# A change to a kernel

A Trainium2 kernel in raw Bass. Each change is traced through the code before it is run; then its result is given, and at the end why.

## The inputs

From the reference program:

~~~python
D_MODEL = 1024
BATCH = 1
SEQ = 1024
DEPTH = 2
CHUNK = 64
N_META = 16
N_HEADS_A = 8
HEAD_DIM = 64
D_A = N_HEADS_A * HEAD_DIM
N_IDX_HEADS = 8
IDX_DIM = HEAD_DIM
TOPK_MAX = 256
POOL_WINDOWS = (2, 4, 8, 16)
N_POOL_GROUPS = len(POOL_WINDOWS)
D_B = D_MODEL // 2
POOL_GROUP_DIM = D_B // N_POOL_GROUPS
Q_BLOCK = 128
ROPE_THETA = 10000.0
EPS = 1e-6
NEG_INF = -1e30
IN_WIDTHS = (D_A, HEAD_DIM, HEAD_DIM, D_A, D_B, D_B, N_IDX_HEADS * IDX_DIM, IDX_DIM, N_IDX_HEADS, 2 * D_MODEL)
D_IN = sum(IN_WIDTHS)
DEPTH_2 = 1
GRID_W = 64
NA_HEADS = 8
NA_KH_MAX = 8
NA_KW = 16
NA_WIDTH = NA_HEADS * HEAD_DIM
SWA_Q_HEADS = 8
SWA_KV_HEADS = 2
SWA_WINDOW = 128
SWA_BLOCK = 128
SWA_Q_WIDTH = SWA_Q_HEADS * HEAD_DIM
SWA_KV_WIDTH = SWA_KV_HEADS * HEAD_DIM
ROPE_THETA_2 = 500000.0
ROPE_DIM = HEAD_DIM // 4
D_FF = 4 * D_MODEL
IN_WIDTH = 3 * NA_WIDTH + SWA_Q_WIDTH + 2 * SWA_KV_WIDTH + 2 * D_MODEL
DEEPNORM_ALPHA = (2.0 * DEPTH_2) ** 0.25
LN_EPS = 1e-5
MASK_VALUE = -1e30
def setup_inputs(seed=0):
    out = dict(first_inputs(seed))
    for name, value in second_inputs(seed + 1).items():
        if name != "x":
            out[name + "_2"] = value
    return out
def setup_inputs(seed=0):
    import zlib
    import numpy as np
    out = dict(_drawn_inputs(seed))
    spreads = {}
    factors = {'meta_tokens': 3.588,
     'q_norm_gain': 8.0,
     'k_norm_gain': 8.0,
     'pool_b': 6.192,
     'ln0_b_2': 2.797,
     'b_in_2': 8.0,
     'na_rpb_2': 8.0,
     'swa_sink_2': 8.0,
     'w_branch_na_2': 3.879,
     'w_branch_swa_2': 4.924,
     'w_out_2': 3.046,
     'b_out_2': 3.352,
     'ln1_b_2': 2.782,
     'b_ff1_2': 7.003,
     'b_ff2_2': 3.33,
     'ln2_b_2': 2.794}
    for name, (base, spread) in spreads.items():
        noise = np.random.default_rng([zlib.crc32(name.encode()), seed]).standard_normal(out[name].shape)
        drawn = base * np.exp(spread * noise) if base else spread * noise
        out[name] = jnp.asarray(drawn.astype(out[name].dtype))
    for name, factor in factors.items():
        out[name] = (out[name] * factor).astype(out[name].dtype)
    return out
~~~

## The kernel

This version passes the check below. Parts that the changes do not touch are left out, as marked.

~~~python
from contextlib import ExitStack
import numpy as np
import concourse.bass as bass
from concourse import mybir
F32 = mybir.dt.float32
F32R = mybir.dt.float32r
ALU = mybir.AluOpType
ACT = mybir.ActivationFunctionType
AX = mybir.AxisListType
P = 128
D = 1024
KC = D // P
# ... lines 13 to 45 left out
PASSES, STEPS, UNITS = 7, 7, 28
LAST_UNIT = PASSES * UNITS - 1
# ... lines 48 to 61 left out
COUNTS_ON = dict(unit="projected", weight_rounded="weight_hi", weight_split="weight_lo", rows_hi="normed_hi",
                 rows_lo="normed_lo_dve", sums_made="bias_step", bank_read="residual", bank_read_act="raw_copied",
# ... lines 64 to 67 left out
class Signals:
# ... lines 69 to 83 left out
    def dma(self, name, *key):
        return self.inc(name, *key, by=16)
    def at(self, name, *key):
        if self.known is not None:
            return self.sem(name), self.known[(name, *key)]
        return self.sem(name), 1
def program(nc, a, known):
    ctx = ExitStack()
    with ctx:
        S = Signals(ctx, nc, known)
# ... lines 94 to 127 left out
        X = sb("X", [P, KC, TP])
# ... lines 129 to 166 left out
        weight_quads, row_split, stage = [wr0, wr1, wr2, wr3, wr4, wr5], [rows_split0, rows_split1], [stage0, stage1]
# ... lines 168 to 203 left out
        split_d = dram("split_scratch", [STEPS, P, 2 * 4 * BANK])
# ... lines 205 to 308 left out
        def split_stored(s):
            return (f"split_out{s % 2}", s)
# ... lines 311 to 314 left out
        def rows_there(s, k):
            if rows_from_store(s):
                return (f"rows_in{s % 2}", s)
            return ("rows_lo", s, next(end for _, end in row_parts(s) if end > k) - 1)
# ... lines 319 to 485 left out
        def _(sp):
            sp.dma_start(ident[:], a["c_ident"]).then_inc(*S.dma("identity"))
# ... lines 488 to 496 left out
                      (b_o[:, 1, :], a["b_ff2_2"][0].rearrange("(k p) -> p k", p=P)),
                      (sink[:, 0, :], bass.AP(a["swa_sink_2"].tensor, 0, [[0, P], [1, HEADS]]))]
            for i, name in enumerate(("ln0", "ln1", "ln2")):
                for dst, part in ((ln_g, "g"), (ln_b, "b")):
                    src = a[f"{name}_{part}_2"]
                    src = src if i == 0 else src[0]
                    consts.append((dst[:, i, :], src.rearrange("(k p) -> p k", p=P)))
            for half in range(2):
                for which, name in enumerate(("q_norm_gain", "k_norm_gain")[0:2 - half]):
                    consts.append((qk_gain[half * HD:(half + 1) * HD, :, which], a[name].rearrange("l d -> d l")))
            def constants_in(group, some):
                for i in some:
                    sp.dma_start(consts[i][0], consts[i][1], allow_slow_non_contiguous=True).then_inc(*S.dma("constants", i))
            def constants_landed(group, last):
                sp.wait_ge(*S.at("constants", last))
                sp.nop().then_inc(*S.inc("constants_here", group))
            def rpb_pad():
                n_rpb = HEADS * 15 * 31
                flat = lambda ap: ap.rearrange("(a n) -> a n", a=1)
                for i, (dst, src) in enumerate(((flat(rpb_d[0:RPB_PAD]), a["c_swmask"][0:1, 0:RPB_PAD]),
                                                (flat(rpb_d[RPB_PAD + n_rpb:]), a["c_swmask"][0:1, 0:RPB_PAD]),
                                                (rpb_d[RPB_PAD:RPB_PAD + n_rpb].rearrange("(a n) -> a n", a=8),
                                                 a["na_rpb_2"][0].rearrange("h i j -> h (i j)")))):
                    sp.dma_start(dst, src).then_inc(*S.dma("rpb_pad", i))
            def skewed_bands(some):
                sp.wait_ge(*S.at("rpb_pad", 2))
                for h, g in some:
                    first = RPB_PAD + (15 * h - 8) * 31 + STRIP * g + STRIP - 1
                    src = bass.AP(rpb_d.tensor, first, [[31, 2 * ROWS - 1], [-1, STRIP], [1, STRIP]])
                    sp.dma_start(band_d[h, :, g].rearrange("w i n -> i w n"), src).then_inc(*S.dma("bands", "skewed", h, g))
            def strip_bands(some):
                sp.wait_ge(*S.at("bands", "skewed", HEADS - 1, 2))
                for h, g in some:
                    src = bass.AP(band_d.tensor, band_d[h, 0, g, ROWS - 1].offset,
                                  [[3 * (2 * ROWS - 1) * STRIP, STRIP], [-STRIP, ROWS], [1, P]])
                    sp.dma_start(strip_d[h, :, :, g].rearrange("r w n -> w r n"), src).then_inc(*S.dma("bands", "strips", h, g))
            tables = [(h, g) for h in range(HEADS) for g in range(3)]
            band_steps = {nload[("ya", 0, 1)]: lambda: (rpb_pad(), skewed_bands(tables), strip_bands(tables))}
            def quad_in(q, name, *waits):
                for w in waits:
# ... lines 537 to 546 stand in the diff
                    sp.wait_ge(*S.at(*split_stored(s % STEPS)))
                    sp.dma_start(row_split[s % 2][:].bitcast(F32).rearrange("p h k n -> p (h k n)"), split_d[s % STEPS])\
                        .then_inc(*S.dma(f"rows_in{s % 2}", s))
# ... lines 550 to 562 stand in the diff
                        elif j == 4:
                            quad_in(q + 1, "A22", ("weight_split", first + 19))
                    if q == PASSES - 1 and j == 5:
                        for n in (before_passes, before_passes + 1):
                            sp.wait_ge(*S.at("weight_split", first + 23))
                            sp.dma_start(raw_of(n).rearrange("p (k n) -> p k n", k=KC), loads[n][1])\
                                .then_inc(*S.dma(f"weights_last{n % 2}", n))
            constants_in(0, range(2))
            for n, (job, src, cols, rows) in enumerate(loads[:before_passes]):
                if n == RAW:
                    constants_landed(0, 1)
                    constants_in(1, range(2, len(consts)))
                    constants_landed(1, len(consts) - 1)
                if n >= RAW:
                    sp.wait_ge(*S.at("weight_lo", n - RAW))
                sp.dma_start(raw[:, n % RAW, :].rearrange("p (k n) -> p k n", k=KC)[:, 0:rows, 0:cols], src)\
                    .then_inc(*S.dma(f"weights{n % RAW}", n))
                if n in band_steps:
                    band_steps[n]()
                if job == ("out2", 3):
                    quad_in(0, "A11", ("projected", ("y2", 7)))
                    quad_in(0, "A12")
                if job == ("out2", 5):
                    quad_in(0, "A21")
                    quad_in(0, "A22")
            for q in range(PASSES):
                pass_transfers(q)
            for n in range(before_passes + 2, len(loads)):
                sp.wait_ge(*S.at("weight_lo", n - 2))
                sp.dma_start(raw_of(n).rearrange("p (k n) -> p k n", k=KC), loads[n][1])\
                    .then_inc(*S.dma(f"weights_last{n % 2}", n))
            for t in range(NQ):
                sp.wait_ge(*S.at("scaled", 2, t))
                if t >= 4:
                    sp.wait_ge(*S.at(f"output{t % 4}", t - 4))
                sp.dma_start(a["out"][0, t * P:(t + 1) * P, :], final_rows(t)).then_inc(*S.dma(f"output{t % 4}", t))
            for t in range(NQ - 4, NQ):
                sp.wait_ge(*S.at(f"output{t % 4}", t))
        @block.tensor
        def _(pe):
# ... lines 603 to 879 left out
            def norm_users(key, jobs, emptied_by):
                for n, job in enumerate(jobs):
# ... lines 882 to 884 left out
                    elif n == 1 and key != ("rms", 1):
# ... lines 886 to 940 left out
            for l in range(DEPTH):
# ... lines 942 to 955 left out
                for c in range(5):
                    if c in (2, 3):
                        project(("q", l, c), hi_lo(H), pieces1, [("raw_copied", "q", l, c)])
                    elif c == 4:
# ... lines 960 to 1046 left out
            for c in range(4):
# ... lines 1048 to 1053 left out
                def before_na(k):
                    if k in (0, 1):
                        part_of(("nav", c), [6 + k])
                    elif k == 2:
                        turn_values("nav", c, 2)
                    elif k == 3:
# ... lines 1060 to 1097 left out
            def unit(n):
# ... lines 1099 to 1103 left out
                w, x = wring[:, n % RING], row_split[s % 2]
# ... lines 1105 to 1110 left out
                mm.then_inc(*S.inc("unit", n))
            for n in range(LAST_UNIT + 1):
                unit(n)
                if n == 2:
                    mean_square(("ln", 1), 1)
            free[0] = [emptied(LAST_UNIT - 3 + i) for i in range(4)]
            free[1] = [emptied(LAST_UNIT - 11 + i) for i in range(4)]
# ... lines 1118 to 1146 left out
            def final_pair(g, waits):
                for e in waits:
                    pe.wait_ge(*S.at(*e))
                for i in range(2):
                    t = 2 * g + i
                    cols = slice(t * P, (t + 1) * P)
                    sums = (final_sum[:, cols], X[:, 6, cols], X[:, 7, cols])
                    for n, part in enumerate(sums):
# ... lines 1155 to 1191 left out
        def weight_hi(act, n):
            if n < len(loads):
                job, _, cols, rows = loads[n]
                if n in (before_passes, before_passes + 1):
                    act.wait_ge(*S.at("unit", LAST_UNIT - 4 if n == before_passes else LAST_UNIT))
                elif n >= 2:
# ... lines 1198 to 1237 left out
        def act_attention_a(act, l, between):
# ... lines 1239 to 1243 left out
            def split_out(j):
                act.wait_ge(*S.at("gated", "a", l, j))
                cols = cols_a(j)
                act.activation(QS[:, 0:HEADS:2, cols], gated_a[:, slot_a(j), :, 0:cols.stop - cols.start], ACT.Copy)\
                    .then_inc(*S.inc("attn_hi", l, j))
            for k in range(N + 8):
# ... lines 1250 to 1266 left out
                if k >= 8 and units[k - 8]["h"] == HEADS - 1:
                    split_out(units[k - 8]["j"])
# ... lines 1269 to 1275 left out
            split_out(-1)
# ... lines 1277 to 1290 left out
        def _(act):
# ... lines 1292 to 1295 left out
            def unit_hi(n):
                if n > LAST_UNIT:
                    return
                q, j, i = unit_of(n)
                if n >= RING:
                    act.wait_ge(*S.at("unit", n - RING))
                elif n < 2:
# ... lines 1303 to 1310 left out
            def root(key, rows=slice(0, P), cols=slice(0, TP)):
                sq, rt, y = chain_temps(key)
                rt, sq, y = rt[rows, cols], sq[rows, cols], y[rows, cols]
                if from_sums(key):
                    sums, banks = mean_square_of(key)
                    i = 1 if key[0] == "ln" else 0
                    act.wait_ge(*S.at("mean_square", *key))
                    act.activation(in_banks(rt, banks), sums, ACT.Ln, bias=eps[:, i:i + 1])\
# ... lines 1319 to 1339 left out
            for l in range(DEPTH):
# ... lines 1341 to 1394 left out
                def take_q(c):
# ... lines 1396 to 1400 left out
                    elif c == 3:
# ... lines 1402 to 1438 left out
                def take_qi(c):
# ... lines 1440 to 1442 left out
                    elif c == 1:
# ... lines 1444 to 1448 left out
                def gate_a(c, slot, wait):
                    if c == 0:
# ... lines 1451 to 1453 left out
                        act.dma_start(sg_d[c], tm[:, slot, :]).then_inc(*S.dma(f"gate_out{c % 2}", "a", l, c))
# ... lines 1455 to 1460 left out
                    act.dma_start(sg_d[c], tm[:, slot, :]).then_inc(*S.dma(f"gate_out{c % 2}", "a", l, c))
# ... lines 1462 to 1471 left out
                for c in range(4):
                    for at, (hh, j) in enumerate(index_order(c)):
# ... lines 1474 to 1481 left out
                        elif at == 2:
                            after(("qi", l, c + 1) if c < 3 else ("gatea", l, 0))
                        if (hh, j) != ROT:
# ... lines 1485 to 1488 left out
                            elif nrelu == 0:
# ... lines 1490 to 1524 left out
                for m in range(8):
# ... lines 1526 to 1534 left out
                    elif m == 0:
# ... lines 1536 to 1539 left out
                for m in range(7):
# ... lines 1541 to 1545 left out
                    act.dma_start(ga_d[m], tm[:, m % 2, :]).then_inc(*S.dma(f"ma_out{m % 2}", l, m))
                    after(("ma", l, m))
                def keep_last_gate(k):
                    if k == 2:
# ... lines 1550 to 1553 left out
                        act.wait_ge(*S.at("gate_kept", "ma", l))
                        act.dma_start(ga_d[7], tm[:, 1, :]).then_inc(*S.dma("ma_out1", l, 7))
                    elif k == 4:
                        after(("ma", l, 7))
                act_attention_a(act, l, keep_last_gate)
                for m in range(8):
                    if m == 7:
                        act.wait_ge(*S.at("mix_in1", "b", l, 7))
                        act.activation(tm[:, 1, :], tm[:, 1, :], ACT.Sigmoid).then_inc(*S.inc("late_sigmoid", "ma", l))
                    act.wait_ge(*S.at("projected", ("ya", l, m)))
                    after(("ya", l, m))
                    split_hi("mix_hi", (l, m), H[:, 0, m, :], tm[:, m % 2, :], [("mixed", l, m)])
            def act_post(n):
                q, j, i = unit_of(n)
                bank = unit_bank(n)
                if j == 0 and q not in (3, 5):
                    act.wait_ge(*S.at("unit", n))
                    if q % 2 == 0:
                        to = hid[(1, 0)][:, i, :]
                        if q:
                            act.wait_ge(*S.at("made_rows", q - 1, 4))
                    else:
                        to = kept_v[:, i // 2, i % 2 * BANK:(i % 2 + 1) * BANK]
                        act.wait_ge(*S.at("scaled", 1, 1, KC - 1))
                    act.activation(to, bank, ACT.Copy).then_inc(*S.inc("bank_read_act", n))
                elif j == 1 and q % 2 == 0:
                    act.wait_ge(*S.at("unit", n))
                    if q:
                        act.wait_ge(*S.at("made_rows", q - 1, 5))
                    x, b = hid[(0, 0)][:, i, :], 4 * q + i
                    act.activation(x, bank, ACT.Relu, bias=b_ff1[:, b:b + 1]).then_inc(*S.inc("bank_read_act", n))
                    act.wait_ge(*S.at("bank_read_act", n))
                    act.activation(x, x, ACT.Square).then_inc(*S.inc("hidden_ready_act", q, 0, 0, i))
            def act_square(n):
                q, j, i = unit_of(n)
                if q % 2 or j < 4:
                    return
                a_half, t = ((1, 0), (1, 1), (0, 1))[j - 4]
                x = hid[(a_half, t)][:, i, :]
                act.wait_ge(*S.at("bank_read", n))
# ... lines 1594 to 1599 stand in the diff
                q, j = divmod(s, STEPS)
                src, landed = step_rows(q, j)
                for w in [made(q, j, first)] if s == 2 else landed:
                    act.wait_ge(*S.at(*w))
                act.wait_ge(*S.at("unit", 4 * (s - 1) - 1))
                if s < STEPS + 2:
                    act.wait_ge(*S.at(*split_stored(s - 2)))
                act.activation(row_split[s % 2][:, 0, first:end, :], src[:, first:end, :], ACT.Copy)\
                    .then_inc(*S.inc("rows_hi", s, end - 1))
            def last_rounded(n):
                q, j, i = unit_of(n)
                if q != PASSES - 1 or j not in (1, 4, 5, 6):
                    return
                a_half, t = {1: (0, 0), 4: (1, 0), 5: (1, 1), 6: (0, 1)}[j]
                act.wait_ge(*S.at("hidden_ready_act", q, a_half, t, i))
                act.wait_ge(*S.at("weight_split", UNITS * q + {1: -1, 4: 11, 5: 15, 6: 19}[j]))
                act.activation(last_hi[(a_half, t)][:, i, :], hid[(a_half, t)][:, i, :], ACT.Copy)\
                    .then_inc(*S.inc("last_rounded", a_half, t, i))
            def ln(i, jobs):
                key = ("ln", i)
                def finish(h, chunks=range(KC)):
                    for c in chunks:
                        x = norm_x(key, c, h)
                        act.wait_ge(*S.at("scaled", i, h, c))
                        act.activation(x, x, ACT.Identity, bias=ln_b[:, i, c:c + 1]).then_inc(*S.inc("ln_normed", i, h, c))
                        if i == 0:
                            split_hi("normed_hi", ("ln", i, h, c), H[:, 0, c, norm_cols(key, h)], x, [ln_normed(i, h, c)])
                        elif h == 0:
                            if c == 4:
                                act.wait_ge(*S.at("projected", ("out2", 7)))
                            split_hi("normed_hi", ("ln", i, h, c), row_split[c // 4][:, 0, c % 4, :], x, [ln_normed(i, h, c)])
                act.preload_act_table_set(LOG_AND_EXP)
                for c in range(KC):
                    square(key, 0, c, ("centered", i, 0, c))
                if i == 1:
                    for n in range(4):
                        unit_hi(n)
                    root((*key, 0), cols=norm_cols(key, 0))
                    finish(0, range(4))
                    for c in range(KC):
                        square(key, 1, c, ("centered", i, 1, c))
                    unit_hi(4)
                    unit_hi(5)
                    act_post(0)
# ... lines 1644 to 1653 stand in the diff
                            rows_hi(2, k - 1, k)
                        unit_hi(8 + k)
                    rows_hi(2, 3, 4)
                    return
                after(jobs[0])
                root((*key, 0), cols=norm_cols(key, 0))
                finish(0)
                for c in range(KC):
                    square(key, 1, c, ("centered", i, 1, c))
                after(jobs[1])
                root((*key, 1), cols=norm_cols(key, 1))
                finish(1)
            for c in range(6):
                act.wait_ge(*S.at("residual", DEPTH - 1, c))
                after(("out", DEPTH - 1, c))
            ln(0, [("out", DEPTH - 1, 6), ("out", DEPTH - 1, 7)])
            def gate_m2(m, slot, wait):
                act.wait_ge(*S.at("projected", ("m2", m)))
                act.wait_ge(*S.at(*wait))
                if m == 0:
                    after(("m2", m))
                act.activation(tm[:, slot, 0:SEQ], ps2(psum_of[("m2", m)]), ACT.Sigmoid,
                               bias=b_in2[:, MG2 // P + m:MG2 // P + m + 1]).then_inc(*S.inc("m2_sigmoid", m))
                act.wait_ge(*S.at("m2_sigmoid", m))
                act.dma_start((ga_d if m < 8 else gb_d)[m % 8][:, 0:SEQ], tm[:, slot, 0:SEQ])\
                    .then_inc(*S.dma(f"m2_out{slot}", m))
                if m:
                    after(("m2", m))
            for m in range(M2_FIRST):
                gate_m2(m, m % 2, (f"m2_out{m % 2}", m - 2) if m >= 2 else ("scaled", 0, 1, KC - 1))
            def biased(what, c, col, slot, name, waits):
                act.wait_ge(*S.at("projected", (what, c)))
                for w in waits:
                    act.wait_ge(*S.at(*w))
                to, of = tm[:, slot, 0:SEQ], ps2(psum_of[(what, c)])
                if what in ("nak", "naq", "nav"):
                    to, of = by_strips(to), by_rows(of)
                act.activation(to, of, ACT.Identity,
                               bias=b_in2[:, col // P + c:col // P + c + 1]).then_inc(*S.inc(name, what, c))
                after((what, c))
# ... lines 1694 to 1713 left out
            for c in range(4):
# ... lines 1715 to 1719 left out
                def values_of(k):
                    if k == 2:
                        biased("nav", c, NAV0, (c + 1) % 2, "v_biased", store_free(c, "n"))
                    elif k == 3:
# ... lines 1724 to 1728 left out
            for c in range(4):
# ... lines 1730 to 1733 left out
                for m in M2_BEFORE[c]:
# ... lines 1735 to 1740 left out
                    act.dma_start(gb_d[m - 8][:, 0:SEQ], kept[:, m % 2, :]).then_inc(*S.dma(f"m2_out{m % 2}", m))
                    after(("m2", m))
                def split_branch(k):
                    if k >= 4 and k % 2 == 0 and (k - 4) // 2 < 7:
                        b = (k - 4) // 2
                        split_hi("branches_hi", (b,), H[:, 0, b, 0:SEQ], tm[:, 2 + b % 2, 0:SEQ], [(f"attn_in{b % 2}", b)])
                def keep_beside(k):
                    job = ("swq", c + 1) if c < 3 else ("m2", M2_BESIDE[0])
                    to, column = (tm[:, 3, :], SWQ0 // P + c + 1) if c < 3 else (kept[:, 1, :], MG2 // P + M2_BESIDE[0])
                    if k in (13, 15):
                        i = k // 15
                        act.wait_ge(*S.at("projected", job))
                        act.wait_ge(*(S.at("q_stacked", "swq", c) if c < 3 else S.at("m2_out1", 13)))
                        act.activation(to[:, i * BANK:(i + 1) * BANK], big[i][:, 2 * BANK:3 * BANK], ACT.Identity,
                                       bias=b_in2[:, column:column + 1]).then_inc(*S.inc(*beside_kept(job, i)))
                    elif k == 17:
                        if c == 3:
                            act.wait_ge(*S.at(*beside_kept(job, 1)))
                            act.dma_start(gb_d[job[1] - 8][:, 0:SEQ], to).then_inc(*S.dma("m2_out1", job[1]))
                        after(job)
                def between(k):
                    keep_beside(k)
                    if c == 3:
                        split_branch(k)
                act_attention(act, [u for u in units_b["s"] if u["c"] == c], between)
            split_hi("branches_hi", (7,), H[:, 0, 7, 0:SEQ], tm[:, 1, 0:SEQ], [("gated", "s", 3, 1)])
            for m in range(8):
                if m + 8 in M2_BESIDE:
                    t = tm[:, 2 + m % 2, 0:SEQ]
                    act.wait_ge(*S.at(f"mix2_in{m % 2}", "b", m))
                    act.activation(t, t, ACT.Sigmoid).then_inc(*S.inc("late_sigmoid", m))
                for job in (("y1", m), ("y2", m)):
                    act.wait_ge(*S.at("projected", job))
                    after(job)
                split_hi("mix_hi", (2, m), SP2[:, 0, m, :], tm[:, m % 2, 0:SEQ], [("mixed", 2, m)])
            for m in range(8):
                t = tm[:, 2 + m % 2, 0:SEQ]
                act.wait_ge(*S.at(f"h_old{m % 2}", m))
                act.activation(t, t, ACT.Identity, scale=ALPHA, bias=b_o[:, 0, m:m + 1]).then_inc(*S.inc("h_scaled", m))
                if m < 6:
                    act.wait_ge(*S.at("projected", ("out2", m)))
                    after(("out2", m))
# ... lines 1783 to 1788 stand in the diff
                if q == 0 and j == 6:
                    for c in (2 * i, 2 * i + 1):
                        act.wait_ge(*S.at("rows_lo", 6, 3))
                        act.activation(X[:, c, 0:SEQ], X[:, c, 0:SEQ], ACT.Identity, scale=ALPHA, bias=b_o[:, 1, c:c + 1])\
                            .then_inc(*S.inc("h_scaled", "ff", c))
                if n > 4:
                    last_rounded(n - 1)
                act_post(n)
                act.wait_ge(*S.at("unit", n))
# ... lines 1798 to 1804 stand in the diff
            for m in range(6):
                act.wait_ge(*S.at("projected", ("ff2", 3, m)))
                after(("ff2", 3, m))
            for t in range(NQ):
                act.wait_ge(*S.at("centered", 2, t // 2))
                act.wait_ge(*S.at("final_turned", t))
                act.activation(final_rows(t), final_turn(t), ACT.Square, bias=final_stat[:, 0, t:t + 1],
                               accum_out=final_stat[:, 1, t:t + 1]).then_inc(*S.inc("squared", "ln", 2, t))
                if t % 2:
                    pair = slice(t - 1, t + 1)
                    act.wait_ge(*S.at("variance", "ln", 2, t // 2))
                    act.activation(final_stat[:, 3, pair], final_stat[:, 2, pair], ACT.Sqrt)\
                        .then_inc(*S.inc("rstd_part", "ln", 2, t // 2))
        @block.gpsimd
        def _(pool):
            def lo_part(ins, name, *key):
                ins.then_inc(*S.inc(name, *key))
            def subtract(name, key, dst, src, hi, waits):
                for w in waits:
                    pool.wait_ge(*S.at(*w))
                pool.tensor_tensor(dst, src, hi.bitcast(F32), ALU.subtract).then_inc(*S.inc(name, *key))
            def weight_lo(n):
                if n < len(loads):
                    _, _, cols, rows = loads[n]
                    view = lambda ap: ap.rearrange("p (k n) -> p k n", k=KC)[:, 0:rows, 0:cols]
                    subtract("weight_lo", (n,), view(wsp[:, split_slot(n), 1, :]), view(raw_of(n)),
                             view(wsp[:, split_slot(n), 0, :]), [("weight_hi", n)])
            def after(job):
                n = nload[job] + 2
                if n < before_passes or nload[job] >= before_passes:
                    weight_lo(n)
            def unit_lo(n):
                if n > LAST_UNIT:
                    return
                q, j, i = unit_of(n)
                subtract("weight_split", (n,), wring[:, n % RING, 1], weight_quads[ROLES[q][STEP_SLOT[j]]][:, :, i * P:(i + 1) * P],
                         wring[:, n % RING, 0], [("weight_rounded", n)])
            def sums(q, which, i):
                if q >= PASSES:
                    return
                cols = slice(i * P, (i + 1) * P)
                a11, a12, a21, a22, s1 = (quad_buffer(q, name)[:, :, cols] for name in ("A11", "A12", "A21", "A22", "S1"))
                s3 = weight_quads[ROLES[q]["A21"]][:, :, cols]
                to, x, y, op, waits = {
                    1: (s1, a21, a22, ALU.add, [quad_landed(q, "A21"), quad_landed(q, "A22")] +
                        ([("weight_split", UNITS * (q - 1) + 20 + i)] if q else [])),
                    3: (s3, a11, a21, ALU.subtract, [quad_landed(q, "A11"), sum_made(q, 1, i)]),
                    2: (a11, s1, a11, ALU.subtract, [sum_made(q, 3, i), ("weight_split", UNITS * q + i)]),
                    4: (a12, a12, a11, ALU.subtract, [("sums_made", q, 2, i), ("weight_split", UNITS * q + 4 + i)])}[which]
                for w in waits:
                    pool.wait_ge(*S.at(*w))
                pool.tensor_tensor(to, x, y, op).then_inc(*S.inc("sums_made", q, which, i))
            def load(name, key, dst, src, waits):
                for w in waits:
                    pool.wait_ge(*S.at(*w))
                pool.dma_start(dst, src).then_inc(*S.dma(name, *key))
# ... lines 1861 to 1875 left out
            for l in range(DEPTH):
# ... lines 1877 to 1957 left out
                def split_out(j):
                    cols = cols_a(j)
                    subtract("attn_lo", (l, j), QS[:, 1:HEADS:2, cols], gated_a[:, slot_a(j), :, 0:cols.stop - cols.start],
                             QS[:, 0:HEADS:2, cols], [("attn_hi", l, j)])
                for k in range(len(units) + 8):
# ... lines 1963 to 1967 left out
                                  (f"ma_out{c % 2}", l, 6 + c) if c < 2 else (f"yb_out{c % 2}", l, 4 + c)])
                    if k < len(units):
                        u = units[k]
                        pool.wait_ge(*S.at("exped", *u["key"]))
                        if u["h"] == 0 and before_a(u["j"], 2) is not None:
                            pool.wait_ge(*S.at("meta_turned", l, before_a(u["j"], 2)))
                        pool.tensor_copy(meta_p[:, slot_a(u["j"]), u["h"] * META:(u["h"] + 1) * META],
                                         rows_a[:, k % 2, 0:META]).then_inc(*S.inc("meta_kept", *u["key"]))
                    if k >= 8 and units[k - 8]["h"] == HEADS - 1:
                        split_out(units[k - 8]["j"])
                if last_a(l) < 0:
                    split_out(-1)
                for m in range(-2, 8):
                    if m >= 0:
                        after(("ya", l, m))
                    n = m + 2
                    if n < 8:
                        load(f"mix_in{n % 2}", ("a", l, n), tm[:, n % 2, :], ga_d[n],
                             [(f"ma_out{n % 2}", l, n), ("gated", "a", l, last_a(l)) if n < 2 else ("mix_lo", l, n - 2)])
                        load(f"mix_in{n % 2}", ("b", l, n), tm[:, 2 + n % 2, :], gb_d[n],
                             [(f"yb_out{n % 2}", l, n)] + ([("mixed", l, n - 2)] if n >= 2 else []))
                for m in range(-2, 6):
                    if m >= 0:
                        after(("out", l, m))
                        if l < DEPTH - 1:
                            store("x_saved", (l, m), xT_d[m], X[:, m, :], [("residual", l, m)])
                    n = m + 2
                    if n < 8:
                        load(f"x_old{n % 2}", (l, n), tm[:, 2 + n % 2, :], xT_d[n],
                             [("x_stored",) if l == 0 else ("x_saved", l - 1, 7),
                              ("mixed", l, 6 + n) if n < 2 else ("residual", l, n - 2)])
            def ln(i, jobs):
                key = ("ln", i)
                pair_sums(key, 0)
                if i == 0:
                    after(jobs[0])
                    after(jobs[1])
                else:
                    for n in range(4):
                        unit_lo(n)
# ... lines 2008 to 2013 stand in the diff
                for hh in range(2):
                    load("bias_in", (c, hh), bias_e[:, hh, :, :], strip_d[2 * c + hh].rearrange("r w g n -> (r w) g n"),
                         [("bands", "strips", HEADS - 1, 2), z2_free] +
                         ([("masked", *units_b["n"][16 * c - 1]["key"])] if c else []))
            def bias_tables(c, hh):
                if hh == 0:
                    pool.wait_ge(*S.at("bias_in", c, 1))
                    pool.wait_ge(*S.at("block2_consts", 4))
                e = bias_e[:, hh, :, :]
                by_key = lambda ap: ap.rearrange("p g (r n) -> p g r n", r=ROWS)
                pool.tensor_scalar(e, e, 1.0 / SCALE, None, ALU.mult).then_inc(*S.inc("bias_step", c, hh, "scaled"))
                pool.wait_ge(*S.at("bias_step", c, hh, "scaled"))
                for g in range(3):
                    strip = by_key(e)[:, g]
                    pool.tensor_tensor(strip, strip, rowmask[:, 0:2 * ROWS:2].unsqueeze(2).broadcast_to([P, ROWS, STRIP]), ALU.add)\
                        .then_inc(*S.inc("bias_step", c, hh, "rows", g))
                for g in range(3):
                    pool.wait_ge(*S.at("bias_step", c, hh, "rows", g))
                    pool.tensor_tensor(by_key(bias_i[:, hh, :, :])[:, g], by_key(e)[:, g],
                                       colmask[:, g, :].unsqueeze(1).broadcast_to([P, ROWS, STRIP]), ALU.add)\
                        .then_inc(*(S.inc("bias_ready", c, hh) if g == 2 else S.inc("bias_step", c, hh, "columns", g)))
            for m in range(3):
                after(("m2", m))
            for c in range(KC):
                cols = slice(META, META + SEQ)
                store("ln_saved", (c,), xT_d[c][:, 0:SEQ], X[:, c, cols], [ln_normed(0, 1, c)])
            wide = a["c_colmask"].shape[1] * GRID
            grid = a["c_colmask"].tensor
            rows_free = 13 * STRIP
            for i, (dst, src) in enumerate((
                    (trig2[:], a["c_trig2"]), (swmask[:], a["c_swmask"]),
                    (colmask[:].rearrange("p g n -> p (g n)"),
                     bass.AP(grid, 3 * STRIP * wide + 2 * STRIP, [[0, ROWS], [wide, STRIP], [1, 3 * STRIP]])),
                    (rowmask[0:rows_free], bass.AP(grid, 0, [[2 * wide, 13], [0, STRIP], [1, 2 * ROWS]])),
                    (rowmask[rows_free:], bass.AP(grid, 24 * wide, [[0, 3], [0, STRIP], [1, 2 * ROWS]])))):
                pool.wait_ge(*S.at(*z2_free))
                pool.dma_start(dst, src, allow_slow_non_contiguous=True).then_inc(*S.dma("block2_consts", i))
            for m in range(3, M2_FIRST):
                after(("m2", m))
# ... lines 2053 to 2076 left out
                if c < 3:
                    cosines(c + 1)
                    store(f"attn_out{c % 2}", (4 + c,), at_d[4 + c], tm[:, c % 2, 0:SEQ],
                          [("gated", "s", c, 1)])
            for k in range(-2, 7):
                if k >= 0:
                    subtract("branches_lo", (k,), H[:, 1, k, 0:SEQ], tm[:, 2 + k % 2, 0:SEQ], H[:, 0, k, 0:SEQ],
                             [("branches_hi", k)])
                n = k + 2
                if n < 7:
                    load(f"attn_in{n % 2}", (n,), tm[:, 2 + n % 2, 0:SEQ], at_d[n],
                         [("attn_out0", 6), ("attn_out1", 5), ("q_stacked", "swq", 3)] if n < 2
                         else [("branches_lo", n - 2)])
            after(("m2", M2_BESIDE[0]))
            def load_gate_b(n):
                load(f"mix2_in{n % 2}", ("b", n), tm[:, 2 + n % 2, 0:SEQ], gb_d[n][:, 0:SEQ],
                     [("mixed", 2, n - 2)] if n >= 2 else [("branches_lo", 6 - n), ("m2_out0", 14), ("m2_out1", 15)])
            def load_gate_a(n):
                load(f"mix2_in{n % 2}", ("a", n), tm[:, n % 2, 0:SEQ], ga_d[n][:, 0:SEQ],
                     [("mix_lo", 2, n - 2)] if n >= 2 else [("branches_lo", 7)] if n else [])
            load_gate_b(0)
            load_gate_a(0)
            load_gate_b(1)
            subtract("branches_lo", (7,), H[:, 1, 7, 0:SEQ], tm[:, 1, 0:SEQ], H[:, 0, 7, 0:SEQ], [("branches_hi", 7)])
            load_gate_a(1)
            for m in range(8):
                after(("y1", m))
                after(("y2", m))
                if m < 6:
                    load_gate_a(m + 2)
                    load_gate_b(m + 2)
            for m in range(8):
                load(f"h_old{m % 2}", (m,), tm[:, 2 + m % 2, 0:SEQ], xT_d[m][:, 0:SEQ],
                     [("ln_saved", 7), ("mixed", 2, 6 + m) if m < 2 else ("residual", 2, m - 2)])
                if m in (4, 5):
                    for i in range(4):
                        sums(0, (1, 3)[m - 4], i)
                if m < 6:
                    after(("out2", m))
            ln(1, [("out2", 6), ("out2", 7)])
# ... lines 2117 to 2132 stand in the diff
                    sums(q + 1, 2, r - 23)
                if q % 2 and r == 27:
                    sums(q + 1, 4, 0)
                if q and q % 2 == 0 and r < 3:
                    sums(q, 4, r + 1)
                if n == LAST_UNIT - 1:
                    weight_lo(before_passes)
            weight_lo(before_passes + 1)
            for m in range(6):
                after(("ff2", 3, m))
        @block.vector
        def _(dve):
            steps = [0]
            def step(ins):
                steps[0] += 1
                ins.then_inc(*S.inc("vector_step", steps[0]))
                dve.wait_ge(*S.at("vector_step", steps[0]))
            def wait(*events):
                for e in events:
                    dve.wait_ge(*S.at(*e))
            def rstd(key, name, src, eps, rows=slice(0, P), cols=slice(0, TP), banks=3, between=None):
                va, rt, out = (t[rows, cols] for t in chain_temps(key))
                wait(("rstd_part", *key, 0) if from_sums(key) else name)
                dve.tensor_scalar(in_banks(va, banks), src, eps, None, ALU.add).then_inc(*S.inc("variance", *key))
                if between:
                    between()
                wait(("rstd_part", *key, 2), ("variance", *key))
                step(dve.scalar_tensor_tensor(rt, rt, -0.5, va, ALU.mult, ALU.mult))
                dve.scalar_tensor_tensor(out, rt, 1.5, out, ALU.add, ALU.mult).then_inc(*S.inc("rstd", *key))
                wait(("rstd", *key))
            def rotate(key, x, y, src, sin, last=None):
                wait(("rotated", *key), ("times_cos", *key))
                dve.tensor_tensor(y, src, sin, ALU.mult).then_inc(*S.inc("rot_times_sin", *key))
                wait(("rot_times_sin", *key))
            def stack_q(name, key, src, dst):
                for hh in range(2):
                    own, other = slice(hh * HD, (hh + 1) * HD), slice((1 - hh) * HD, (2 - hh) * HD)
                    wait(("q_hi", name, *key, hh))
                    dve.tensor_tensor(dst(hh, other), src[own], dst(hh, own).bitcast(F32), ALU.subtract)\
                        .then_inc(*(S.inc("q_stacked", name, *key) if hh else S.inc("stack_part", name, *key)))
# ... lines 2173 to 2319 left out
            def subtract_lo(key, h, c):
# ... lines 2321 to 2323 left out
                if key == ("ln", 1):
                    dve.tensor_tensor(row_split[c // 4][:, 1, c % 4, :], x, row_split[c // 4][:, 0, c % 4, :].bitcast(F32),
                                      ALU.subtract).then_inc(*S.inc("rows_lo", c // 4, c % 4))
# ... lines 2327 to 2398 left out
            for l in range(DEPTH):
# ... lines 2400 to 2514 left out
                def residual(m, h=None):
# ... lines 2516 to 2522 left out
                    elif h is None:
# ... lines 2524 to 2529 left out
                for m in range(6):
# ... lines 2531 to 2533 left out
                    elif m >= 2:
# ... lines 2535 to 2543 left out
            def made_rows(q, j):
# ... lines 2545 to 2551 left out
                elif j == 2:
                    wait(("made_rows", q, 3))
                else:
                    wait(("rows_lo", STEPS * q + j - 2, 3))
# ... lines 2556 to 2562 left out
            def rows_lo(s, first, end):
# ... lines 2564 to 2567 left out
                dve.tensor_tensor(row_split[s % 2][:, 1, first:end, :], src[:, first:end, :],
                                  row_split[s % 2][:, 0, first:end, :].bitcast(F32), ALU.subtract)\
                    .then_inc(*S.inc("rows_lo", s, end - 1))
            def ln(i, residual):
# ... lines 2572 to 2605 left out
                for k in range(4):
# ... lines 2607 to 2610 left out
                    if k > 1:
                        rows_lo(2, k - 2, k - 1)
                first_rows(3)
                rows_lo(2, 2, 3)
                rows_lo(2, 3, 4)
# ... lines 2616 to 2688 left out
            def post(n):
# ... lines 2690 to 2692 left out
                wait(("unit", n))
# ... lines 2694 to 2700 left out
                if q % 2:
# ... lines 2702 to 2704 left out
                    elif j in (2, 6):
# ... lines 2706 to 2708 left out
                    elif j in (3, 5):
# ... lines 2710 to 2739 left out
            for n in range(LAST_UNIT + 1):
# ... lines 2741 to 2743 left out
                if i == 0 and s > 1:
                    for first, end in row_parts(s + 1):
                        rows_lo(s + 1, first, end)
# ... lines 2747 to 2757 left out
            last_split(LAST_UNIT - 1)
            last_split(LAST_UNIT)
# ... lines 2760 to 2826 left out
def constants():
    f = np.float32
    c = {"c_ident": np.eye(P, dtype=f)}
    def rotation(half, period):
        r = np.zeros((P, P), f)
        for m in range(P):
# ... lines 2833 to 2835 left out
            elif d < period:
# ... lines 2837 to 2887 left out
~~~

## The check

Each version is built for the chip and then run in the instruction-level simulator with its race detector on. The run must end, and the outputs must be finite and agree with the reference within bounds. A version can fail by a data race, a semaphore race, a deadlock, NaN or inf, wrong values, a read of memory that it has not written, or a refusal by the build. The simulator fills memory that was never written with NaN and refuses most reads of bytes that still belong to an earlier tile.

## Change 1, to the kernel above

~~~diff
--- before.py
+++ after.py
@@ -537,10 +537,6 @@
                     sp.wait_ge(*S.at(*w))
                 event, *key = quad_landed(q, name)
                 sp.dma_start(quad_buffer(q, name)[:], weight_quad(q, name)).then_inc(*S.dma(event, *key))
-            def split_out(s):
-                sp.wait_ge(*S.at("rows_lo", s, 3))
-                sp.dma_start(split_d[s], row_split[s % 2][:].bitcast(F32).rearrange("p h k n -> p (h k n)"))\
-                    .then_inc(*S.dma(*split_stored(s)))
             def rows_in(s):
                 if s < STEPS * PASSES and rows_from_store(s):
                     sp.wait_ge(*S.at("unit", 4 * (s - 1) - 1))
@@ -550,13 +546,11 @@
             def pass_transfers(q):
                 first = UNITS * q
                 for j in range(STEPS):
-                    if q == 0:
-                        split_out(j)
                     rows_in(STEPS * q + j + 1)
                     if q + 1 < PASSES:
                         if j == 1:
                             quad_in(q + 1, "A11", ("weight_split", UNITS * (q - 1) + 27) if q else ("projected", ("out2", 7)))
-                        elif j == (3 if q % 2 or q == 0 else 2):
+                        if j == (5 if q == 0 else 3 if q % 2 else 2):
                             quad_in(q + 1, "A12", ("weight_split", first + 11), ("sums_made", q, 4, 3))
                         if j == 3:
                             quad_in(q + 1, "A21", ("weight_split", first + 15))
@@ -1594,6 +1588,10 @@
                 act.activation(x, x, ACT.Relu).then_inc(*S.inc("hidden_relu", n))
                 act.wait_ge(*S.at("hidden_relu", n))
                 act.activation(x, x, ACT.Square).then_inc(*S.inc("hidden_ready_act", q, a_half, t, i))
+            def split_out(s):
+                act.wait_ge(*S.at("rows_lo", s, 3))
+                act.dma_start(split_d[s], row_split[s % 2][:].bitcast(F32).rearrange("p h k n -> p (h k n)"))\
+                    .then_inc(*S.dma(*split_stored(s)))
             def rows_hi(s, first, end):
                 if s >= STEPS * PASSES or rows_from_store(s):
                     return
@@ -1644,10 +1642,12 @@
                     finish(0, range(4, KC))
                     act_post(1)
                     unit_hi(6)
+                    split_out(0)
                     root((*key, 1), cols=norm_cols(key, 1))
                     act_post(2)
                     act_post(3)
                     unit_hi(7)
+                    split_out(1)
                     for k in range(4):
                         finish(1, (k, k + 4))
                         if k:
@@ -1783,6 +1783,8 @@
             ln(1, [("out2", 6), ("out2", 7)])
             for n in range(4, LAST_UNIT + 1):
                 q, j, i = unit_of(n)
+                if q == 0 and i == 2 and j >= 2:
+                    split_out(j)
                 if i == 0 and n > 4:
                     for first, end in row_parts(STEPS * q + j + 1):
                         rows_hi(STEPS * q + j + 1, first, end)
@@ -1798,7 +1800,7 @@
                 if n > 5:
                     unit_hi(n + RING)
                 act_square(n)
-                if n == LAST_UNIT - 1:
+                if n == LAST_UNIT - 4:
                     weight_hi(act, before_passes)
             last_rounded(LAST_UNIT)
             weight_hi(act, before_passes + 1)
@@ -2008,6 +2010,8 @@
                     pool.wait_ge(*S.at("unit", 0))
                     unit_lo(4)
                     unit_lo(5)
+                    for i in range(4):
+                        sums(0, 2, i)
             ln(0, [("out", DEPTH - 1, 6), ("out", DEPTH - 1, 7)])
             z2_free = ("normed_lo_dve", "ln", 0, 1, 7)
             def bias_loads(c):
@@ -2117,16 +2121,12 @@
             for n in range(LAST_UNIT + 1):
                 q, r = divmod(n, UNITS)
                 unit_lo(n + RING)
-                if n == 0:
-                    pool.wait_ge(*S.at("unit", 2))
-                    for i in range(4):
-                        sums(0, 2, i)
                 if n == UNITS:
                     for i, (to, part) in enumerate(((final_gain, "g"), (final_bias, "b"))):
                         load("final_rows_in", (i,), to, bass.AP(a[f"ln2_{part}_2"].tensor, 0, [[0, P], [1, D]]),
                              [("scaled", 1, 1, KC - 1)] if i == 0 else [])
-                if 12 <= n < 16:
-                    sums(0, 4, n - 12)
+                if 8 <= n < 12:
+                    sums(0, 4, n - 8)
                 if q % 2 and 8 <= r < 12:
                     sums(q, 4, r - 8)
                 if 23 <= r < 27:
~~~

### Trace

1. The hunks in order.
   - SP: `split_out` (DMA `row_split[s % 2]` to `split_d[s]`, semaphore `split_out{s % 2}`) leaves the sync queue.
   - SP: the `split_out(j)` call is dropped from `pass_transfers`. For q = 0 the load of A12 for pass 1 moves from j = 3 to j = 5, and `elif` becomes `if`.
   - ACT: `split_out` is defined on the scalar queue.
   - ACT `ln`: `split_out(0)` comes after `unit_hi(6)`, and `split_out(1)` after `unit_hi(7)`.
   - ACT loop: `split_out(j)` for q = 0, i = 2, j ≥ 2.
   - ACT loop: `weight_hi(act, before_passes)` moves from n = 194 to n = 191 (`LAST_UNIT` = 7·28−1 = 195).
   - Pool `ln(1)`: `sums(0, 2, 0..3)` comes after `unit_lo(5)`.
   - Pool loop: the same sums and the wait on `("unit", 2)` are removed at n = 0, and `sums(0, 4, i)` moves from n = 12..15 to n = 8..11.

2. Legality of the moved DMA. It goes from SBUF to DRAM, without cast or transpose, and is issued by ACT. The Trainium skill on DMA says plain transfers from SP or ACT are both hardware-generated and end on the same 16 engines. Issue order gives no completion order, so every hazard below has to rest on a semaphore. The kernel already issues `act.dma_start` elsewhere. The SP code has no remaining call to the removed name.

3. Does `split_out(s)` read finished bytes? It waits on `("rows_lo", s, 3)`, the last quarter of the low half, incremented by DVE. DVE's subtract reads the high half that ACT wrote, so the low half follows the high half. For s = 0 and 1 the same event comes from `subtract_lo` with `("rows_lo", c // 4, c % 4)`, so (0,3) is c = 3 and (1,3) is c = 7. This is the same wait as on SP, so the source is complete.

4. Is the source overwritten too soon? The writer of the same parity is `rows_hi(s + 2)`, which waits `split_stored(s - 2)` under `if s < STEPS + 2`, that is, up to step 8. These waits now stand on the queue that issues the DMAs, so the order on ACT decides deadlock.
   - `rows_hi(2, ...)` runs in the k loop of `ln`, after `split_out(0)` was issued.
   - `rows_hi(3)` at n = 8 needs store 1, issued in `ln`.
   - `rows_hi(4)` at n = 12 needs store 2, issued at n = 10.
   - Middle trip: `rows_hi(6)` at n = 20 needs store 4, issued at n = 18.
   - Last: `rows_hi(7)` at n = 24 needs store 5 (n = 22), and `rows_hi(8)` at n = 28 needs store 6 (n = 26).
   
   Every store is issued before its waiter. DVE's low write reads the new high half, so it is behind the same wait.

5. Can ACT block for ever on `rows_lo(j, 3)` at n = 4j+2? The previous trip executed `act.wait_ge(*S.at("unit", n))` for n = 4j+1. That unit multiplies `x = row_split[s % 2]`, whose chunks are announced by `rows_there`, ending in `rows_lo`. For j = 2 this is unit 9, for j = 6 unit 25. The awaited event has already been needed by a completed unit.

6. The two stores in `ln`. Before `split_out(0)`, ACT has executed `act_post(0)`, which waits for `("unit", 0)`, and that unit uses step 0's rows. `split_out(1)` needs chunks 4..7 of half 0. Their `finish(0, range(4, KC))` precedes it, and so does `root((*key, 1), ...)`, so DVE is not starved of its second reciprocal root. ACT's later output is only `finish(1, ...)` and what follows. DVE's order in `ln`, where the subtracts would have to follow a wait on those for a cycle, is in left-out lines. The printed tail shows only `rows_lo(2, ...)` there, so no cycle is visible.

7. Semaphore `split_out0` takes stores 0, 2, 4, 6. Could store 2 help satisfy the wait for store 0? The Trainium skill on DMA warns that two transfers in flight on one semaphore can mix counts. Store 2 is issued at n = 10, after ACT itself waited for store 0 in `rows_hi(2)`. Store 4 at n = 18 follows the wait in `rows_hi(4)`, and store 6 at n = 26 the one in `rows_hi(6)` at n = 20. `split_out1` runs likewise with 1, 3, 5. Only one is in flight per semaphore.

8. Readers of `split_d`: `rows_in` on SP waits `split_stored(s % STEPS)`. The definition of `rows_from_store` is left out, but `rows_hi(7)` and `rows_hi(8)` carrying the store waits fits steps of pass 1 being made, not loaded. Loads then begin with step 14, whose wait is unit 51, well after the ACT waits for stores 5 and 6. Reading `split_d` and refilling `row_split` are then both ordered by waits.

9. SP order in q = 0: A11 at j = 1, A21 at j = 3 (`weight_split` 15), A22 at j = 4 (19), A12 at j = 5 (`weight_split` 11 and `sums_made(0,4,3)`). The last is made by Pool at n = 11. Does Pool at n ≤ 13 need anything of pass 1? Its first need is `sums(1, 1, ...)` at r = 23 onward, which takes A21 and A22. The A12 units 32..35 come at n = 26..29. No cycle. Other passes keep j = 3 or 2, and `if` in place of `elif` changes nothing because j = 1 is not among them.

10. Pool `sums(0, 2, i)` writes A11 in place as `s1 - a11`. Readers of the old A11 are ACT `unit_hi(i)` and Pool `unit_lo(i)` for i = 0..3, and sum 3. The waits are `sum_made(0, 3, i)` and `("weight_split", i)`, and `unit_lo` itself waits `weight_rounded`. Did the removed `("unit", 2)` wait guard more? Units read `wring` and `row_split`, not the quad buffers, so it delayed Pool and protected none of these bytes.

11. `sums(0, 4, i)` at n = 8..11 waits `sums_made(0,2,i)` and `weight_split` 4+i, i.e. 4..7. With the loop starting at `unit_lo(n + RING)` after `unit_lo(5)`, RING is 6, so units up to 14 are split by n = 8. A12's readers are covered by the same event.

12. `weight_hi(before_passes)` at n = 191 waits `("unit", LAST_UNIT - 4)` = 191, which ACT has just awaited. Its raw data is loaded by SP at q = 6, j = 5, after `rows_in(48)` (unit 187) and `weight_split` 191 (Pool n = 185). Nothing there needs ACT past n = 191.
    Does it overwrite ring slots of units 192..195? Those occupy slots 0..3, and 190 and 191 occupy slots 4 and 5. `split_slot` is left out, but a wait at unit 191 matches slots 4 and 5. The shared count `weight_rounded="weight_hi"` keeps its order, since `unit_hi(195)` is issued at n = 189.

13. No fault was found. The riskiest access is ACT's store of `row_split` against the next rows of the same parity, closed by `act.wait_ge(*S.at(*split_stored(s - 2)))` with every store issued earlier. The residue is the unseen slot map behind step 12 and the DVE order in step 6. The forecast is a pass.

Verdict before the run: it passes the check (chance of passing: 84 in 100).

### Result

The version passed the check.

## Why change 1 passed

A near version deadlocked:

~~~text
DeadlockException: Deadlock detected!
simulate(): machine quiescent with 39 timeline(s) still parked — deadlock:
  core 0 I-15909: parked on SemWait { wait: SyncWait { sync_type: semaphore, id: 127, ant_name: Some("normed_lo_dve"), wait_mode: sem_ge_imm, wait_value: Some(57), wait_reg: None }, receive_overhead_ns: 29 }
  core 0 I-22800: parked on SemWait { wait: SyncWait { sync_type: semaphore, id: 115, ant_name: Some("split_out0"), wait_mode: sem_ge_imm, wait_value: Some(16), wait_reg: None }, receive_overhead_ns: 8 }
[cut]
~~~

From that version to this one:

~~~diff
--- before.py
+++ after.py
@@ -1643,8 +1643,10 @@
                     act_post(1)
                     unit_hi(6)
+                    split_out(0)
                     root((*key, 1), cols=norm_cols(key, 1))
                     act_post(2)
                     act_post(3)
                     unit_hi(7)
+                    split_out(1)
                     for k in range(4):
                         finish(1, (k, k + 4))
@@ -1782,7 +1784,5 @@
             for n in range(4, LAST_UNIT + 1):
                 q, j, i = unit_of(n)
-                if n in (4, 5):
-                    split_out(n - 4)
-                elif q == 0 and i == 2 and j >= 2:
+                if q == 0 and i == 2 and j >= 2:
                     split_out(j)
                 if i == 0 and n > 4:
~~~

The change moves each `row_split` store onto the scalar queue. That same queue later waits for the store before it overwrites the slot. In `rows_hi`, `if s < STEPS + 2` leads to `act.wait_ge(*S.at(*split_stored(s - 2)))`, so each store must be issued earlier in ACT's own program order.

The tightest place is inside `ln`: its k loop calls `rows_hi(2, k - 1, k)`, which needs store 0. Here `split_out(0)` follows `unit_hi(6)` and `split_out(1)` follows `unit_hi(7)`, both before that loop.

The near version issued them only at n = 4 and 5 of the later loop, through `if n in (4, 5): split_out(n - 4)`. ACT therefore stopped on a semaphore that only its own later instruction could raise. The message fits: I-22800 is parked on `split_out0` >= 16, likely that wait in `rows_hi(2)`. I-15909, parked on `normed_lo_dve` >= 57 (the counter that `rows_lo` uses), is likely downstream, since `rows_lo` follows the high rows.

The deciding rule comes from the code: an engine must issue a transfer before it waits for it. The later stores keep that rule: store j issues at n = 4j+2, and `rows_hi(j + 2)` waits at n = 4j+4.

On a chip. No chip run of this version is shown, and a pass in the simulator leaves that open.

The trace in hindsight. Step 4 decided it: it placed `rows_hi(2, ...)` after `split_out(0)`, exactly what the near version violated. Step 9 is false in "Its first need is `sums(1, 1, ...)` at r = 23 onward": the printed call under `23 <= r < 27` is `sums(q + 1, 2, r - 23)`, which for q = 0 works on S1 and A11. The no-cycle finding there survives in the run. Step 6 left DVE's order open, and its "only `rows_lo(2, ...)`" passes over the `first_rows(3)` printed in the same tail. Steps 8 and 12 rested on the left-out `rows_from_store` and `split_slot`; the pass shows no deadlock or detected race from them in the simulator, without showing those lines.

To carry over. When a transfer is moved onto the queue of an engine that also waits for its completion, place each issue before that engine's first wait for that same transfer, including waits in setup code ahead of the main loop.
